# A change to a kernel

A Trainium2 kernel in Tile for eight cores. Each change is traced through the code before it is run; then its result is given, and at the end why.

## The inputs

From the reference program:

~~~python
D_MODEL = 1024
BATCH = 1
SEQ = 1024
DEPTH = 1
CHUNK = 64
Q_BLOCK = 128
SB_HEADS = 8
SB_HEAD_DIM = 64
SB_WIDTH = SB_HEADS * SB_HEAD_DIM
HG_HEADS = 4
HG_HEAD_DIM = 128
HG_WIDTH = HG_HEADS * HG_HEAD_DIM
N_BRANCH = 2
D_FF = 4 * D_MODEL
IN_COLS = 3 * SB_WIDTH + 4 * HG_WIDTH + N_BRANCH * D_MODEL
EPS = 1e-6
kernel_name = "hybrid_stickbreak_hgrn2_gated_merge"
_drawn_inputs = setup_float32
def setup_float32(seed: int = 0) -> dict:
    key = jax.random.key(0)
    ks = jax.random.split(key, 14)
    f32 = jnp.float32
    def nrm(k, shape, fan_in):
        return jax.random.normal(k, shape, f32) * (fan_in ** -0.5)
    return {
        "x": jax.random.normal(ks[0], (BATCH, SEQ, D_MODEL), f32),
        "norm1_g": 1.0 + 0.05 * jax.random.normal(ks[1], (DEPTH, D_MODEL), f32),
        "w_in": nrm(ks[2], (DEPTH, D_MODEL, IN_COLS), D_MODEL),
        "b_gate": 0.05 * jax.random.normal(ks[3], (DEPTH, N_BRANCH * D_MODEL), f32),
        "lb_logits": 0.5 * jax.random.normal(ks[4], (DEPTH + 1, HG_WIDTH), f32),
        "hg_norm_g": 1.0 + 0.05 * jax.random.normal(ks[5], (DEPTH, HG_WIDTH), f32),
        "w_o_sb": nrm(ks[6], (DEPTH, SB_WIDTH, D_MODEL), SB_WIDTH),
        "w_o_hg": nrm(ks[7], (DEPTH, HG_WIDTH, D_MODEL), HG_WIDTH),
        "w_out": nrm(ks[8], (DEPTH, D_MODEL, D_MODEL), D_MODEL),
        "norm2_g": 1.0 + 0.05 * jax.random.normal(ks[9], (DEPTH, D_MODEL), f32),
        "w_ff1": nrm(ks[10], (DEPTH, D_MODEL, D_FF), D_MODEL),
        "w_ff2": nrm(ks[11], (DEPTH, D_FF, D_MODEL), D_FF),
        "final_g": 1.0 + 0.05 * jax.random.normal(ks[12], (D_MODEL,), f32),
    }
def setup_float32(seed=0):
    import zlib
    import numpy as np
    out = dict(_drawn_inputs(seed))
    spreads = {}
    factors = {'b_gate': 6.422, 'lb_logits': 2.921, 'hg_norm_g': 3.533}
    for name, (base, spread) in spreads.items():
        noise = np.random.default_rng([zlib.crc32(name.encode()), seed]).standard_normal(out[name].shape)
        drawn = base * np.exp(spread * noise) if base else spread * noise
        out[name] = __import__('jax').numpy.asarray(drawn.astype(out[name].dtype))
    for name, factor in factors.items():
        out[name] = (out[name] * factor).astype(out[name].dtype)
    return out
def setup_inputs():
    return {k: jnp.asarray(v).astype(jnp.bfloat16) for k, v in setup_float32(0).items()}
~~~

## The kernel

This version passes the check below.

~~~python
from concourse import mybir
import concourse.bass as bass
from concourse.masks import make_identity, make_upper_triangular, make_lower_triangular
BF = mybir.dt.bfloat16
F = mybir.dt.float32
AF = mybir.ActivationFunctionType
ALU = mybir.AluOpType
EPS = 1e-6
GROUPS = [list(range(8))]
NEG = -30000.0
CLAMP = 80.0
BIG = 1.0e30
def input_shard_spec():
    return {"x": (None, ("core_a", "core_b", "hbm"), None)}
def kernel(tc, ins, outs):
    nc = tc.nc
    out = outs[0]
    x = ins["x"]
    w_in = ins["w_in"][0]
    pid = nc.partition_id()
    half = pid % 2
    hp = (pid // 2) * 2
    hd = pid // 2
    def sync_dep(later, earlier):
        tc.add_manual_dep(later.ins, earlier.ins.name, mybir.DependencyInfo(mybir.DependencyClass.Sync, mybir.DependencyReason.DATA), reason="pace")
    def order_dep(later, earlier):
        tc.add_manual_dep(later.ins, earlier.ins.name, mybir.DependencyInfo(mybir.DependencyClass.NoSync, mybir.DependencyReason.DATA), reason="order")
    import contextlib
    es = contextlib.ExitStack()
    per = es.enter_context(tc.sbuf_pool(name="per", bufs=1))
    psum = es.enter_context(tc.psum_pool(name="psum", bufs=1))
    def mm_bank(dt=F, n=512):
        return psum.tile([128, n], dt, tag="mm", bufs=2, name="mmb")
    def z_bank():
        return psum.tile([128, 512], F, tag="z", bufs=4, name="zb")
    W1 = per.tile([128, 8, 4096], BF, tag="W1", name="W1")
    WOS = per.tile([128, 4, 1024], BF, tag="WOS", name="WOS")
    WOH = per.tile([128, 4, 1024], BF, tag="WOH", name="WOH")
    WOUT = per.tile([128, 8, 1024], BF, name="WOUT")
    ident = per.tile([128, 128], BF, name="ident")
    identf = per.tile([128, 128], F, name="identf")
    ones = per.tile([128, 128], BF, name="ones")
    prmT = per.tile([128, 32], F, name="prmT")
    xT = per.tile([128, 8, 128], BF, name="xT")
    fgb = per.tile([128, 1024], BF, name="fgb")
    gT_all = per.tile([128, 2, 8, 128], BF, name="gT_all")
    oR = per.tile([128, 2, 4, 128], BF, name="oR")
    epst = per.tile([128, 1], F, name="epst")
    ph1 = tc.sbuf_pool(name="ph1", bufs=1)
    p1 = ph1.__enter__()
    apool = tc.sbuf_pool(name="att", bufs=1)
    ap = apool.__enter__()
    earlyA = tc.sbuf_pool(name="earlyA", bufs=1, side="right")
    pa = earlyA.__enter__()
    earlyB = tc.sbuf_pool(name="earlyB", bufs=1, side="right")
    pe = earlyB.__enter__()
    xnT = pa.tile([128, 8, 8, 128], BF, name="xnT")
    orecv = per.tile([128, 2, 8, 128], BF, name="orecv")
    st_all = per.tile([128, 8, 128], BF, name="st_all")
    ccm = tc.collective(replica_groups=GROUPS, shared_outs=[xnT[:], gT_all[:], orecv[:], st_all[:]], sems=6)
    cc = ccm.__enter__()
    nc.scalar.preload_act_table_set("natural_log_exp_and_others")
    xo = pa.tile([128, 1024], BF, name="xo")
    nc.sync.dma_start(out=xo[:], in_=x[0])
    prm = pa.tile([16, 128], BF, name="prm")
    nc.scalar.dma_start(out=prm[0:8, :], in_=ins["norm1_g"][0].rearrange("(a b) -> a b", b=128))
    nc.scalar.dma_start(out=prm[8:16, :], in_=ins["norm2_g"][0].rearrange("(a b) -> a b", b=128))
    wv3 = w_in.rearrange("(c p) f -> p c f", p=128)
    whi = pa.tile([128, 8, 128], BF, name="whi")
    wh = [pe.tile([128, 8, 128], BF, name="wh%d" % n) for n in range(3)] + [whi]
    wsb = pa.tile([128, 8, 192], BF, name="wsb")
    wg = pa.tile([128, 8, 2, 128], BF, name="wg")
    def load_wh(n):
        off = (1536, 2560, 3072, 2048)[n]
        return nc.sync.dma_start(out=wh[n][:], in_=wv3[:, :, bass.ds(hd * 128 + off, 128)])
    def load_sb(n):
        return nc.sync.dma_start(out=wsb[:, :, n * 64:(n + 1) * 64], in_=wv3[:, :, bass.ds(pid * 64 + n * 512, 64)])
    load_sb(0)
    load_sb(1)
    load_wh(0)
    load_sb(2)
    make_identity(nc, ident[:])
    make_identity(nc, identf[:])
    nc.vector.memset(ones[:], 1.0)
    nc.vector.memset(epst[:], EPS)
    pp = mm_bank(BF, 1024)
    nc.tensor.transpose(pp[:, 0:16], prm[:], ident[0:16, 0:16])
    nc.vector.tensor_copy(prmT[:, 0:16], pp[:, 0:16])
    g1T = prmT[:, 0:8]
    g2T = prmT[:, 8:16]
    xnm = pa.tile([128, 8, 128], BF, name="xnm")
    ss = p1.tile([128, 1], F, name="ss")
    nc.scalar.activation(xnm[:].rearrange("p c f -> p (c f)"), xo[:], AF.Square, accum_out=ss[:])
    rs = p1.tile([128, 1], F, name="rs")
    nc.scalar.activation(rs[:], ss[:], AF.Ln, scale=1.0 / 1024, bias=epst[:])
    nc.scalar.activation(rs[:], rs[:], AF.Exp, scale=-0.5)
    xn = pa.tile([128, 1024], BF, name="xn")
    nc.vector.tensor_scalar(xn[:], xo[:], rs[:], None, op0=ALU.mult)
    pt = mm_bank(BF, 1024)
    for c in range(8):
        nc.tensor.transpose(pt[:, c * 128:(c + 1) * 128], xn[:, c * 128:(c + 1) * 128], ident[:])
    for q in range(2):
        cs = slice(q * 4, q * 4 + 4)
        ev = nc.vector.tensor_tensor(xnm[:, cs, :], pt[:].rearrange("p (c f) -> p c f", f=128)[:, cs, :],
                                g1T[:, cs].unsqueeze(2).to_broadcast([128, 4, 128]), op=ALU.mult)
        inc = cc.remote_dma_broadcast_einops(xnT[:, cs, :, :], xnm[:, cs, :], remote_sem=cc.sems[q], repeat="R p c f -> S p c R f")
    loads = [load_wh(1), load_wh(2), load_wh(3)]
    sync_dep(loads[0], ev)
    for n in range(2):
        loads.append(nc.sync.dma_start(out=wg[:, :, n, :], in_=wv3[:, :, bass.ds(pid * 128 + 3584 + n * 1024, 128)]))
    prm2 = pa.tile([8, 128], BF, name="prm2")
    nc.vector.memset(prm2[:], 0.0)
    nc.gpsimd.dma_start(out=prm2[0:2, :], in_=ins["lb_logits"][:, bass.ds(hd * 128, 128)])
    nc.gpsimd.dma_start(out=prm2[2:4, :], in_=ins["b_gate"][0].rearrange("(a b) -> a b", b=1024)[:, bass.ds(pid * 128, 128)])
    nc.gpsimd.dma_start(out=prm2[4:5, :], in_=ins["hg_norm_g"][0:1, bass.ds(hd * 128, 128)])
    pp = mm_bank(BF, 1024)
    nc.tensor.transpose(pp[:, 0:8], prm2[:], ident[0:8, 0:8])
    nc.vector.tensor_copy(prmT[:, 16:24], pp[:, 0:8])
    lbd = p1.tile([128, 1], F, name="lbd")
    nc.vector.tensor_tensor(lbd[:], prmT[:, 16:17], prmT[:, 17:18], op=ALU.subtract)
    for q in range(2):
        cc.wait_inc(cc.sems[q], inc, acquire=[xnT[:, q * 4:q * 4 + 4, :, :]])
    pt2 = mm_bank(BF, 1024)
    for c in range(8):
        nc.tensor.transpose(pt2[:, c * 128:(c + 1) * 128], xo[:, c * 128:(c + 1) * 128], ident[:])
    nc.scalar.copy(xT[:].rearrange("p c f -> p (c f)"), pt2[:])
    ut = p1.tile([128, 128], BF, name="ut")
    make_upper_triangular(nc, ut[:], val=1.0, diag=False)
    negtri = p1.tile([128, 128], BF, name="negtri")
    make_lower_triangular(nc, negtri[:], val=-1.0, diag=True)
    negm = p1.tile([128, 128], BF, name="negm")
    make_lower_triangular(nc, negm[:], val=NEG, diag=True)
    negones = p1.tile([128, 128], BF, name="negones")
    nc.vector.memset(negones[:], -1.0)
    mb = p1.tile([128, 128], BF, name="mb")
    nc.gpsimd.memset(mb[:], 1.0)
    mb3 = mb[:].rearrange("p (n w) -> p n w", w=8)
    nc.gpsimd.affine_select(out=mb3, in_=mb3, pattern=[[-8, 16], [0, 8]], compare_op=ALU.is_ge, fill=0.0, base=0, channel_multiplier=1)
    nc.gpsimd.affine_select(out=mb3, in_=mb3, pattern=[[8, 16], [1, 8]], compare_op=ALU.is_ge, fill=0.0, base=0, channel_multiplier=-1)
    m8 = p1.tile([128, 128], BF, name="m8")
    nc.gpsimd.memset(m8[:], 0.0)
    m83 = m8[:].rearrange("p (n w) -> p n w", w=16)
    nc.gpsimd.memset(m83[:, :, 8:16], 1.0)
    nc.gpsimd.affine_select(out=m83, in_=m83, pattern=[[-16, 8], [0, 16]], compare_op=ALU.is_ge, fill=0.0, base=0, channel_multiplier=1)
    nc.gpsimd.affine_select(out=m83, in_=m83, pattern=[[16, 8], [0, 16]], compare_op=ALU.is_ge, fill=0.0, base=7, channel_multiplier=-1)
    par = p1.tile([128, 8], F, name="par")
    nc.gpsimd.memset(par[:], 0.0)
    nc.gpsimd.memset(par[:].rearrange("p (a b) -> p a b", b=2)[:, :, 1:2], 1.0)
    flO = p1.tile([128, 1], F, name="flO")
    nc.vector.tensor_copy(flO[:], par[:, bass.ds(pid, 1)])
    flE = p1.tile([128, 1], F, name="flE")
    nc.vector.tensor_scalar(flE[:], flO[:], -1.0, 1.0, op0=ALU.mult, op1=ALU.add)
    def load(dst, src, depth=4):
        d = nc.sync.dma_start(out=dst, in_=src)
        sync_dep(d, loads[-depth])
        loads.append(d)
    def stream(dst, src, piece):
        n = dst.shape[1]
        for a in range(0, n, piece):
            load(dst[:, a:a + piece, :], src[a * 128:(a + piece) * 128, :].rearrange("(a p) f -> p a f", p=128))
    load(fgb[:], ins["final_g"].rearrange("(a b) -> a b", a=1).to_broadcast([128, 1024]))
    stream(WOS, ins["w_o_sb"][0], 1)
    stream(WOH, ins["w_o_hg"][0], 1)
    stream(WOUT, ins["w_out"][0], 1)
    for a in range(8):
        for hh in range(4):
            load(W1[:, a, hh * 1024:(hh + 1) * 1024], ins["w_ff1"][0, a * 128:(a + 1) * 128, hh * 1024:(hh + 1) * 1024])
    xnf = xnT[:].rearrange("p c a f -> p c (a f)")
    QT = p1.tile([128, 1024], BF, name="QT")
    KT = p1.tile([128, 1024], BF, name="KT")
    nc.vector.memset(KT[64:128, :], 0.0)
    def proj_qk(hh):
        b = mm_bank()
        for c in range(8):
            nc.tensor.matmul(b[:], lhsT=wsb[:, c, 0:128], rhs=xnf[:, c, hh * 512:(hh + 1) * 512], start=(c == 0), stop=(c == 7))
        nc.scalar.activation(QT[:, hh * 512:(hh + 1) * 512], b[:], AF.Copy, scale=0.125)
        nc.vector.tensor_copy(KT[0:64, hh * 512:(hh + 1) * 512], b[64:128, :])
    proj_qk(1)
    osend = p1.tile([128, 2, 8, 128], BF, name="osend")
    nc.vector.memset(osend[:, 0], 0.0)
    incs, exps, pres, seq = [], [None], [], [None]
    Sz = [[p1.tile([128, 512], BF, name="Sx%d%d" % (g, j)) for j in range(2)] for g in range(2)]
    for g in range(2):
        for j in range(2):
            nc.vector.memset(Sz[g][j][:], 0.0)
    Ss = [Sz[0][0], Sz[1][0]]
    gsend = p1.tile([128, 2, 8, 128], BF, name="gsend")
    units = [(i, g) for i in range(7, -1, -1) for g in (1, 0) if i < 4 * (g + 1)]
    def pre():
        i, g = units[len(pres)]
        lo = max(0, i * 128 - g * 512)
        r = slice(lo, 512)
        qs = slice(g * 512 + lo, g * 512 + 512)
        z = z_bank()
        nc.tensor.matmul(z[:, r], lhsT=KT[:, i * 128:(i + 1) * 128], rhs=QT[:, qs], start=True, stop=True)
        e = ap.tile([128, 512], F, tag="ze", bufs=2, name="e")
        x_ = nc.scalar.activation(e[:, r], z[:, r], AF.Exp)
        if seq[0] is not None:
            order_dep(x_, seq[0])
        exps[0] = nc.scalar.activation(e[:, r], e[:, r], AF.Ln, bias=1.0)
        sp = ap.tile([128, 512], BF, tag="sp", bufs=4, name="sp")
        nc.vector.scalar_tensor_tensor(sp[:, r], e[:, r], 80.0, z[:, r], op0=ALU.min, op1=ALU.max)
        if i * 128 >= g * 512:
            nc.vector.tensor_tensor(sp[:, lo:lo + 128], sp[:, lo:lo + 128], ut[:], op=ALU.mult)
        pres.append((z, sp))
    for _ in range(4):
        pre()
    first_units = exps[0]
    vp = p1.tile([128, 8, 128], BF, name="vp")
    b = mm_bank()
    for tb in (7, 6, 5, 4, 3, 2, 1, 0):
        for c in range(8):
            nc.tensor.matmul(b[:, tb * 64:(tb + 1) * 64], lhsT=xnT[:, c, tb, :], rhs=wsb[:, c, 128:192], start=(tb == 7 and c == 0), stop=(c == 7), skip_group_check=True)
    b3 = b[:].rearrange("p (a f) -> p a f", f=64)
    nc.vector.tensor_scalar(vp[:, :, 0:64], b3, flE[:], None, op0=ALU.mult)
    nc.vector.tensor_scalar(vp[:, :, 64:128], b3, flO[:], None, op0=ALU.mult)
    xh = pe.tile([128, 8, 4, 128], BF, name="xh")
    for q in range(4):
        cs = slice(q * 2, q * 2 + 2)
        nc.vector.tensor_copy(xh[:, cs, :, :], xnT[:, cs, bass.ds(half * 4, 4), :])
    xhf = xh[:].rearrange("p c a f -> p c (a f)")
    lb = p1.tile([128, 1], F, name="lb")
    omlb = p1.tile([128, 1], F, name="omlb")
    for t_, sc_ in ((lb, -1.0), (omlb, 1.0)):
        nc.scalar.activation(t_[:], lbd[:], AF.Exp, scale=sc_)
        nc.vector.tensor_scalar(t_[:], t_[:], 1.0, None, op0=ALU.add)
        nc.vector.reciprocal(t_[:], t_[:])
    def proj_h(n):
        b = mm_bank()
        for c in range(8):
            nc.tensor.matmul(b[:], lhsT=wh[n][:, c, :], rhs=xhf[:, c, :], start=(c == 0), stop=(c == 7))
        return b
    pf = proj_h(0)
    sgf = pe.tile([128, 512], F, name="sgf")
    order_dep(nc.scalar.activation(sgf[:], pf[:], AF.Sigmoid), first_units)
    sgn = pe.tile([128, 512], BF, name="sgn")
    nc.scalar.activation(sgn[:], pf[:], AF.Sigmoid, scale=-1.0)
    kT = p1.tile([128, 512], BF, name="kT")
    nc.vector.tensor_scalar(kT[:], sgn[:], omlb[:], None, op0=ALU.mult)
    pq = proj_h(1)
    sgq = pe.tile([128, 512], BF, name="sgq")
    nc.scalar.activation(sgq[:], pq[:], AF.Sigmoid)
    qT = p1.tile([128, 512], BF, name="qT")
    nc.vector.tensor_tensor(qT[:], pq[:], sgq[:], op=ALU.mult)
    pg = proj_h(2)
    sgg = pe.tile([128, 512], BF, name="sgg")
    i_ = nc.scalar.activation(sgg[:], pg[:], AF.Sigmoid)
    last_sig = nc.scalar.preload_act_table_set("natural_log_exp_and_others")
    order_dep(last_sig, i_)
    ggT = p1.tile([128, 512], BF, name="ggT")
    nc.vector.scalar_tensor_tensor(ggT[:], pg[:], prmT[:, 20:21], sgg[:], op0=ALU.mult, op1=ALU.mult)
    seq[0] = last_sig
    proj_qk(0)
    iv = p1.tile([128, 4, 128], BF, name="iv")
    b = mm_bank()
    for tb in range(4):
        for c in range(8):
            last_proj = nc.tensor.matmul(b[:, tb * 128:(tb + 1) * 128], lhsT=xh[:, c, tb, :], rhs=whi[:, c, :], start=(tb == 0 and c == 0), stop=(c == 7), skip_group_check=True)
    nc.vector.tensor_copy(iv[:].rearrange("p a f -> p (a f)"), b[:])
    lf = pe.tile([128, 512], F, name="lf")
    i_ = nc.scalar.activation(lf[:], sgf[:], AF.Ln, scale=omlb[:], bias=lb[:])
    order_dep(i_, last_sig)
    Bx = p1.tile([128, 513], F, name="Bx")
    nc.gpsimd.memset(Bx[:, 0:1], 0.0)
    nc.vector.tensor_tensor_scan(Bx[:, 1:513], ones[:, 0:1].to_broadcast([128, 512]), lf[:], 0.0, op0=ALU.mult, op1=ALU.add)
    B = Bx[:, 1:513]
    earlyB.__exit__(None, None, None)
    wk = tc.sbuf_pool(name="wk", bufs=1, reuse_waits="tile")
    wp = wk.__enter__()
    def hgrn():
        sT = p1.tile([128, 4, 128], BF, name="sT")
        def expmul(args, src, name, clamp=None, scale=1.0):
            E = wp.tile([128, 512], BF, tag="E", bufs=3, name="E")
            order_dep(nc.scalar.activation(E[:], args, AF.Exp, scale=scale), last_sig)
            o = wp.tile([128, 512], BF, tag=name, name=name)
            nc.vector.tensor_tensor(o[:], E[:], src[:], op=ALU.mult)
            return o
        Bv = B.rearrange("p (n w) -> p n w", w=128)
        D = wp.tile([128, 512], F, tag="D", bufs=3, name="D")
        nc.gpsimd.tensor_tensor(D[:].rearrange("p (n w) -> p n w", w=128), Bv, Bv[:, :, 127:128].to_broadcast([128, 4, 128]), op=ALU.subtract)
        ki = expmul(D[:], kT, "ki", scale=-1.0)
        D = wp.tile([128, 512], F, tag="D", bufs=3, name="D")
        st = Bx[:, 0:512].rearrange("p (n w) -> p n w", w=128)[:, :, 0:1]
        nc.vector.tensor_tensor(D[:].rearrange("p (n w) -> p n w", w=128), Bv, st.to_broadcast([128, 4, 128]), op=ALU.subtract)
        qi = expmul(D[:], qT, "qi")
        qG = expmul(B, qT, "qG")
        dec = p1.tile([128, 4], F, name="dec")
        order_dep(nc.scalar.activation(dec[:], D[:].rearrange("p (n w) -> p n w", w=128)[:, :, 127], AF.Exp), last_sig)
        yield
        pk = mm_bank(BF, 1024)
        for c in range(4):
            nc.tensor.transpose(pk[:, c * 128:(c + 1) * 128], ki[:, c * 128:(c + 1) * 128], ident[:])
        kd = p1.tile([128, 512], BF, name="kd")
        nc.scalar.copy(kd[:], pk[:, 0:512])
        pkv = mm_bank()
        for c in range(4):
            nc.tensor.matmul(pkv[:, c * 128:(c + 1) * 128], lhsT=kd[:, c * 128:(c + 1) * 128], rhs=iv[:, c, :], start=(c == 0), stop=True, skip_group_check=True)
        S = p1.tile([128, 4, 128], F, name="S")
        Sb = p1.tile([128, 4, 128], BF, name="Sb")
        nc.vector.tensor_copy(S[:, 0, :], pkv[:, 0:128])
        for c in range(1, 4):
            nc.vector.scalar_tensor_tensor(S[:, c, :], S[:, c - 1, :], dec[:, c:c + 1], pkv[:, c * 128:(c + 1) * 128], op0=ALU.mult, op1=ALU.add)
        nc.vector.tensor_copy(Sb[:], S[:])
        inc = cc.remote_dma_broadcast_einops(st_all[:], Sb[:, 3, :], remote_sem=cc.sems[2], repeat="R p f -> S p R f")
        cc.wait_inc(cc.sems[2], inc, acquire=[st_all[:]])
        Sin = p1.tile([128, 128], BF, name="Sin")
        nc.vector.tensor_scalar(Sin[:], st_all[:, bass.ds(hp, 1), :].rearrange("p a f -> p (a f)"), flO[:], None, op0=ALU.mult)
        yield
        Xs = []
        for h in (64, 32, 16, 8):
            w = 2 * h
            n = 512 // w
            D = wp.tile([128, 512], F, tag="D", bufs=3, name="D")
            Bv = B.rearrange("p (n w) -> p n w", w=w)
            (nc.gpsimd if h in (32, 8) else nc.vector).tensor_tensor(D[:].rearrange("p (n w) -> p n w", w=w), Bv, Bv[:, :, h - 1:h].to_broadcast([128, n, w]), op=ALU.subtract)
            E = wp.tile([128, 512], BF, tag="E", bufs=3, name="E")
            Dv = D[:].rearrange("p (n w) -> p n w", w=w)
            Ew = E[:].rearrange("p (n w) -> p n w", w=w)
            order_dep(nc.scalar.activation(Ew[:, :, 0:h], Dv[:, :, 0:h], AF.Exp, scale=-1.0), last_sig)
            order_dep(nc.scalar.activation(Ew[:, :, h:w], Dv[:, :, h:w], AF.Exp), last_sig)
            X = wp.tile([128, 512], BF, tag="X%d" % h, name="X")
            Xv = X[:].rearrange("p (n w) -> p n w", w=w)
            Ev = E[:].rearrange("p (n w) -> p n w", w=w)
            nc.vector.tensor_tensor(Xv[:, :, 0:h], Ev[:, :, 0:h], kT[:].rearrange("p (n w) -> p n w", w=w)[:, :, 0:h], op=ALU.mult)
            nc.vector.tensor_tensor(Xv[:, :, h:w], Ev[:, :, h:w], qT[:].rearrange("p (n w) -> p n w", w=w)[:, :, h:w], op=ALU.mult)
            Xs.append(X)
            if h == 32:
                yield
        yield
        Bv = B.rearrange("p (n w) -> p n w", w=8)
        D = wp.tile([128, 512], F, tag="D", bufs=3, name="D")
        nc.vector.tensor_tensor(D[:].rearrange("p (n w) -> p n w", w=8), Bv, Bv[:, :, 3:4].to_broadcast([128, 64, 8]), op=ALU.subtract)
        nc.vector.tensor_scalar(D[:], D[:], CLAMP, -CLAMP, op0=ALU.min, op1=ALU.max)
        qb = expmul(D[:], qT, "qb")
        kb = expmul(D[:], kT, "kb", scale=-1.0)
        yield
        pb = mm_bank()
        for c in range(4):
            cs = slice(c * 128, (c + 1) * 128)
            nc.tensor.matmul(pb[:, cs], lhsT=kb[:, cs], rhs=qb[:, cs], start=(c == 0), stop=True, skip_group_check=True)
        t1 = wp.tile([128, 512], F, tag="D", bufs=3, name="t1")
        nc.vector.tensor_scalar(t1[:], pb[:], BIG, -BIG, op0=ALU.min, op1=ALU.max)
        t1b = wp.tile([128, 4, 128], BF, tag="E", bufs=3, name="t1b")
        nc.vector.tensor_tensor(t1b[:], t1[:].rearrange("p (c f) -> p c f", f=128), mb[:].unsqueeze(1).to_broadcast([128, 4, 128]), op=ALU.mult)
        p8 = mm_bank()
        for c in range(4):
            cs = slice(c * 128, (c + 1) * 128)
            nc.tensor.matmul(p8[:, cs], lhsT=Xs[3][:, cs], rhs=Xs[3][:, cs], start=(c == 0), stop=True, skip_group_check=True)
        t8 = wp.tile([128, 4, 128], BF, tag="E", bufs=3, name="t8")
        nc.vector.tensor_tensor(t8[:], p8[:].rearrange("p (c f) -> p c f", f=128), m8[:].unsqueeze(1).to_broadcast([128, 4, 128]), op=ALU.mult)
        nc.vector.tensor_tensor(sT[:], t1b[:], t8[:], op=ALU.add)
        yield
        for X, h in zip(Xs[:3], (64, 32, 16)):
            pl = mm_bank()
            for c in range(4):
                cs = slice(c * 128, (c + 1) * 128)
                nc.tensor.matmul(pl[:, cs], lhsT=X[:, cs], rhs=X[:, cs], start=(c == 0), stop=True, skip_group_check=True)
            plv = pl[:].rearrange("p (c f) -> p c f", f=128)
            for j in range(64 // h):
                s0 = j * 2 * h
                nc.vector.tensor_copy(sT[s0:s0 + h, :, s0 + h:s0 + 2 * h], plv[s0:s0 + h, :, s0 + h:s0 + 2 * h])
        yield
        po = mm_bank()
        for c in range(4):
            cs = slice(c * 128, (c + 1) * 128)
            nc.tensor.matmul(po[:, cs], lhsT=iv[:, c, :], rhs=sT[:, c, :], start=(c == 0), stop=False, skip_group_check=True)
            if c > 0:
                nc.tensor.matmul(po[:, cs], lhsT=Sb[:, c - 1, :], rhs=qi[:, cs], start=False, stop=False, skip_group_check=True)
        nc.tensor.matmul(po[:], lhsT=Sin[:], rhs=qG[:], start=False, stop=True, skip_group_check=True)
        osq = wp.tile([128, 512], BF, tag="E", bufs=3, name="osq")
        nc.scalar.activation(osq[:], po[:], AF.Square)
        pn = mm_bank()
        nc.tensor.matmul(pn[:], lhsT=ones[:], rhs=osq[:], start=True, stop=True)
        orr = wp.tile([128, 512], F, tag="D", bufs=3, name="orr")
        order_dep(nc.scalar.activation(orr[:], pn[:], AF.Ln, scale=1.0 / 128, bias=epst[:]), last_sig)
        nc.scalar.activation(orr[:], orr[:], AF.Exp, scale=-0.5)
        og = wp.tile([128, 512], F, tag="D", bufs=3, name="og")
        nc.vector.tensor_tensor(og[:], orr[:], ggT[:], op=ALU.mult)
        nc.vector.tensor_tensor(osend[:, 0, bass.ds(half * 4, 4), :], po[:].rearrange("p (c f) -> p c f", f=128), og[:].rearrange("p (c f) -> p c f", f=128), op=ALU.mult)
        inc_o = cc.remote_dma_broadcast_einops(orecv[:, 0], osend[:, 0], remote_sem=cc.sems[4], rearrange="R p S f -> S p R f")
        incs.append(inc_o)
        yield
    oT = [None, psum.tile([128, 512], F, tag="oT1", name="oT")]
    def attn():
        for u, (i, g) in enumerate(units):
            z, sp = pres[u]
            if oT[g] is None:
                oT[g] = psum.tile([128, 512], F, tag="oT0", name="oT")
            lo = max(0, i * 128 - g * 512)
            diag = i * 128 >= g * 512
            r = slice(lo, 512)
            nc.tensor.matmul(z[:, r], lhsT=negtri[:], rhs=sp[:, r], start=False, stop=False, skip_group_check=True)
            first = i == 4 * g + 3
            if diag:
                nc.tensor.matmul(z[:, lo:lo + 128], lhsT=ident[:], rhs=negm[:], start=False, stop=first, skip_group_check=True)
            if not first:
                lo2 = lo + 128 if diag else 0
                nc.tensor.matmul(z[:, lo2:512], lhsT=negones[:], rhs=Ss[g][:, lo2:512], start=False, stop=True, skip_group_check=True)
            wt = ap.tile([128, 512], BF, tag="wt", bufs=2, name="wt")
            exps[0] = nc.scalar.activation(wt[:, r], z[:, r], AF.Exp)
            if u < 4:
                order_dep(exps[0], last_sig)
            if i > 0:
                sn = Sz[g][1] if Ss[g] is Sz[g][0] else Sz[g][0]
                nc.vector.tensor_tensor(sn[:, r], Ss[g][:, r], sp[:, r], op=ALU.add)
                Ss[g] = sn
            nc.tensor.matmul(oT[g][:, r], lhsT=vp[:, i, :], rhs=wt[:, r], start=first, stop=(i == 0), skip_group_check=True)
            if len(pres) < len(units):
                pre()
            yield
    def gate(n, hh):
        b = psum.tile([128, 512], F, tag="oT0", name="gb")
        for c in range(8):
            m_ = nc.tensor.matmul(b[:], lhsT=wg[:, c, n, :], rhs=xnf[:, c, hh * 512:(hh + 1) * 512], start=(c == 0), stop=(c == 7))
            order_dep(m_, last_proj)
        nc.scalar.activation(gsend[:, n, hh * 4:hh * 4 + 4, :], b[:].rearrange("p (c f) -> p c f", f=128), AF.Identity, bias=prmT[:, 18 + n:19 + n])
    def gates():
        for n in range(2):
            for hh in range(2):
                gate(n, hh)
                if n == 1 and hh == 1:
                    incs.append(cc.remote_dma_broadcast_einops(gT_all[:], gsend[:], remote_sem=cc.sems[3], rearrange="R p n S f -> S p n R f"))
                yield
    gens = {"u": attn(), "h": hgrn(), "g": gates()}
    for step in "hugugughghuhuhuhuhu":
        next(gens[step])
    for gen in gens.values():
        for _ in gen:
            pass
    earlyA.__exit__(None, None, None)
    pw = es.enter_context(tc.sbuf_pool(name="pw", bufs=1, side="right", reuse_waits="tile"))
    W2a = pw.tile([128, 16, 1024], BF, name="W2a")
    stream(W2a, ins["w_ff2"][0][0:2048], 1)
    for g in range(2):
        nc.vector.tensor_copy(osend[:, 1, g * 4:g * 4 + 4, :], oT[g][:].rearrange("p (c f) -> p c f", f=128))
    inc_o = cc.remote_dma_broadcast_einops(orecv[:, 1], osend[:, 1], remote_sem=cc.sems[5], rearrange="R p S f -> S p R f")
    ov = orecv[:].rearrange("p n (a b) f -> p n a b f", b=2)
    cc.wait_inc(cc.sems[3], incs[0], acquire=[gT_all[:]])
    for n, sem in ((0, 4), (1, 5)):
        cc.wait_inc(cc.sems[sem], inc_o, acquire=[orecv[:, n]])
        nc.vector.tensor_tensor(oR[:, n], ov[:, n, :, 0, :], ov[:, n, :, 1, :], op=ALU.add)
    ccm.__exit__(None, None, None)
    wk.__exit__(None, None, None)
    apool.__exit__(None, None, None)
    ph1.__exit__(None, None, None)
    p2 = es.enter_context(tc.sbuf_pool(name="ph2", bufs=1))
    W2b = p2.tile([128, 16, 1024], BF, name="W2b")
    stream(W2b, ins["w_ff2"][0][2048:4096], 1)
    gS = gT_all
    for n in range(2):
        i_ = nc.scalar.activation(gS[:, n], gT_all[:, n], AF.Sigmoid)
        order_dep(i_, exps[0])
    order_dep(nc.scalar.preload_act_table_set("natural_log_exp_and_others"), i_)
    mT = p2.tile([128, 8, 128], BF, name="mT")
    def wo(W, n, jj, b):
        for j in range(4):
            for k in range(4):
                col = (jj * 4 + j) * 128
                nc.tensor.matmul(b[:, j * 128:(j + 1) * 128], lhsT=W[:, k, col:col + 128], rhs=oR[:, n, k, :], start=(j == 0 and k == 0), stop=(k == 3), skip_group_check=True)
        t = p2.tile([128, 512], BF, tag="mt%d" % n, bufs=2, name="t")
        nc.vector.tensor_tensor(t[:], b[:], gS[:, 1 - n, jj * 4:jj * 4 + 4, :].rearrange("p a f -> p (a f)"), op=ALU.mult)
        return t
    ts = [wo(WOH, 0, jj, z_bank()) for jj in range(2)]
    for jj in range(2):
        t = wo(WOS, 1, jj, z_bank())
        nc.vector.tensor_tensor(mT[:, jj * 4:jj * 4 + 4, :].rearrange("p a f -> p (a f)"), ts[jj][:], t[:], op=ALU.add)
    hT = p2.tile([128, 8, 128], F, name="hT")
    hg = p2.tile([128, 8, 128], BF, name="hg")
    for jj in range(2):
        b = mm_bank()
        for j in range(4):
            for k in range(8):
                col = (jj * 4 + j) * 128
                nc.tensor.matmul(b[:, j * 128:(j + 1) * 128], lhsT=WOUT[:, k, col:col + 128], rhs=mT[:, k, :], start=(j == 0 and k == 0), stop=(k == 7), skip_group_check=True)
        js = slice(jj * 4, jj * 4 + 4)
        nc.vector.tensor_tensor(hT[:, js, :], b[:].rearrange("p (c f) -> p c f", f=128), xT[:, js, :], op=ALU.add)
        nc.vector.tensor_tensor(hg[:, js, :], hT[:, js, :], g2T[:, js].unsqueeze(2).to_broadcast([128, 4, 128]), op=ALU.mult)
    aT = p2.tile([128, 32, 128], BF, name="aT")
    for m4 in range(8):
        b = z_bank()
        for j in range(4):
            for k in range(8):
                col = (m4 * 4 + j) * 128
                nc.tensor.matmul(b[:, j * 128:(j + 1) * 128], lhsT=W1[:, k, col:col + 128], rhs=hg[:, k, :], start=(j == 0 and k == 0), stop=(k == 7), skip_group_check=True)
        r = p2.tile([128, 512], F, tag="rl", bufs=2, name="r")
        nc.scalar.activation(r[:], b[:], AF.Relu)
        nc.vector.tensor_tensor(aT[:, m4 * 4:m4 * 4 + 4, :].rearrange("p a f -> p (a f)"), r[:], r[:], op=ALU.mult)
    h = per.tile([128, 1024], F, tag="WOS", name="h")
    for jj in range(2):
        b = mm_bank()
        for j in range(4):
            nc.tensor.transpose(b[:, j * 128:(j + 1) * 128], hT[:, jj * 4 + j, :], identf[:])
        nc.scalar.copy(h[:, jj * 512:(jj + 1) * 512], b[:])
    junk = p2.tile([128, 1024], BF, name="junk")
    s2 = p2.tile([128, 1], F, name="s2")
    nc.scalar.activation(junk[:], h[:], AF.Square, accum_out=s2[:])
    r2 = p2.tile([128, 1], F, name="r2")
    nc.scalar.activation(r2[:], s2[:], AF.Ln, scale=1.0 / 1024, bias=epst[:])
    nc.scalar.activation(r2[:], r2[:], AF.Exp, scale=-1.0)
    y = per.tile([128, 1024], F, tag="WOH", name="y")
    s3 = p2.tile([128, 2], F, name="s3")
    for hh in range(2):
        b = psum.tile([128, 512], F, tag="oT%d" % hh, name="yb")
        hs = slice(hh * 512, (hh + 1) * 512)
        for k in range(32):
            nc.tensor.matmul(b[:], lhsT=aT[:, k, :], rhs=(W2a if k < 16 else W2b)[:, k % 16, hs], start=(k == 0), stop=(k == 31))
        nc.vector.scalar_tensor_tensor(y[:, hs], b[:], r2[:], h[:, hs], op0=ALU.mult, op1=ALU.add)
        nc.scalar.activation(junk[:, hs], y[:, hs], AF.Square, accum_out=s3[:, hh:hh + 1])
    s4 = p2.tile([128, 1], F, name="s4")
    nc.vector.tensor_tensor(s4[:], s3[:, 0:1], s3[:, 1:2], op=ALU.add)
    r3 = p2.tile([128, 1], F, name="r3")
    nc.scalar.activation(r3[:], s4[:], AF.Ln, scale=1.0 / 1024, bias=epst[:])
    nc.scalar.activation(r3[:], r3[:], AF.Exp, scale=-0.5)
    yo = p2.tile([128, 1024], BF, name="yo")
    fin = per.tile([128, 8, 1024], BF, tag="W1", name="fin")
    with tc.collective(replica_groups=GROUPS, shared_outs=[fin[:]], sems=1) as cc:
        nc.vector.scalar_tensor_tensor(yo[:], y[:], r3[:], fgb[:], op0=ALU.mult, op1=ALU.mult)
        inc = cc.remote_dma_broadcast_einops(fin[:], yo[:], remote_sem=cc.sems[0], repeat="R p f -> S p R f")
        cc.wait_inc(cc.sems[0], inc, acquire=[fin[:]])
    nc.sync.dma_start(out=out[0].rearrange("(r p) f -> p r f", p=128), in_=fin[:])
    es.close()
~~~

## The check

Each version is built for the chip and then run in the instruction-level simulator with its race detector on. The run must end, and the outputs must be finite and agree with the reference within bounds. A version can fail by a data race, a semaphore race, a deadlock, NaN or inf, wrong values, a read of memory that it has not written, or a refusal by the build. The simulator fills memory that was never written with NaN and refuses most reads of bytes that still belong to an earlier tile. Tile gives a tile its slot at its first write; tiles of one tag take their slots in the order in which the code first writes them, while other ready work may be reordered; a deadlock over slots is found when the kernel is built.

## Change 1, to the kernel above

~~~diff
--- before.py
+++ after.py
@@ -1,5 +1,7 @@
 from concourse import mybir
 import concourse.bass as bass
+from concourse.libnrt import get_dma_mask_from_physical, logical_to_physical_core_id
+from concourse.replica_groups import CoreAddress
 from concourse.masks import make_identity, make_upper_triangular, make_lower_triangular
 BF = mybir.dt.bfloat16
 F = mybir.dt.float32
@@ -38,11 +40,9 @@
     WOH = per.tile([128, 4, 1024], BF, tag="WOH", name="WOH")
     WOUT = per.tile([128, 8, 1024], BF, name="WOUT")
     ident = per.tile([128, 128], BF, name="ident")
-    identf = per.tile([128, 128], F, name="identf")
     ones = per.tile([128, 128], BF, name="ones")
     prmT = per.tile([128, 32], F, name="prmT")
     xT = per.tile([128, 8, 128], BF, name="xT")
-    fgb = per.tile([128, 1024], BF, name="fgb")
     gT_all = per.tile([128, 2, 8, 128], BF, name="gT_all")
     oR = per.tile([128, 2, 4, 128], BF, name="oR")
     epst = per.tile([128, 1], F, name="epst")
@@ -80,7 +80,6 @@
     load_wh(0)
     load_sb(2)
     make_identity(nc, ident[:])
-    make_identity(nc, identf[:])
     nc.vector.memset(ones[:], 1.0)
     nc.vector.memset(epst[:], EPS)
     pp = mm_bank(BF, 1024)
@@ -108,14 +107,15 @@
     sync_dep(loads[0], ev)
     for n in range(2):
         loads.append(nc.sync.dma_start(out=wg[:, :, n, :], in_=wv3[:, :, bass.ds(pid * 128 + 3584 + n * 1024, 128)]))
-    prm2 = pa.tile([8, 128], BF, name="prm2")
+    prm2 = pa.tile([16, 128], BF, name="prm2")
     nc.vector.memset(prm2[:], 0.0)
     nc.gpsimd.dma_start(out=prm2[0:2, :], in_=ins["lb_logits"][:, bass.ds(hd * 128, 128)])
     nc.gpsimd.dma_start(out=prm2[2:4, :], in_=ins["b_gate"][0].rearrange("(a b) -> a b", b=1024)[:, bass.ds(pid * 128, 128)])
     nc.gpsimd.dma_start(out=prm2[4:5, :], in_=ins["hg_norm_g"][0:1, bass.ds(hd * 128, 128)])
+    nc.gpsimd.dma_start(out=prm2[8:16, :], in_=ins["final_g"].rearrange("(a b) -> a b", b=128))
     pp = mm_bank(BF, 1024)
-    nc.tensor.transpose(pp[:, 0:8], prm2[:], ident[0:8, 0:8])
-    nc.vector.tensor_copy(prmT[:, 16:24], pp[:, 0:8])
+    nc.tensor.transpose(pp[:, 0:16], prm2[:], ident[0:16, 0:16])
+    nc.vector.tensor_copy(prmT[:, 16:32], pp[:, 0:16])
     lbd = p1.tile([128, 1], F, name="lbd")
     nc.vector.tensor_tensor(lbd[:], prmT[:, 16:17], prmT[:, 17:18], op=ALU.subtract)
     for q in range(2):
@@ -158,7 +158,6 @@
         n = dst.shape[1]
         for a in range(0, n, piece):
             load(dst[:, a:a + piece, :], src[a * 128:(a + piece) * 128, :].rearrange("(a p) f -> p a f", p=128))
-    load(fgb[:], ins["final_g"].rearrange("(a b) -> a b", a=1).to_broadcast([128, 1024]))
     stream(WOS, ins["w_o_sb"][0], 1)
     stream(WOH, ins["w_o_hg"][0], 1)
     stream(WOUT, ins["w_out"][0], 1)
@@ -475,6 +474,16 @@
         js = slice(jj * 4, jj * 4 + 4)
         nc.vector.tensor_tensor(hT[:, js, :], b[:].rearrange("p (c f) -> p c f", f=128), xT[:, js, :], op=ALU.add)
         nc.vector.tensor_tensor(hg[:, js, :], hT[:, js, :], g2T[:, js].unsqueeze(2).to_broadcast([128, 4, 128]), op=ALU.mult)
+    sqh = orecv[:, 0]
+    bst = mm_bank()
+    for jj in range(2):
+        js = slice(jj * 4, jj * 4 + 4)
+        nc.scalar.activation(sqh[:, js, :], hT[:, js, :], AF.Square)
+    for j in range(8):
+        nc.tensor.matmul(bst[:, 0:128], lhsT=ones[:], rhs=sqh[:, j, :], start=(j == 0), stop=(j == 7))
+    rb = p2.tile([128, 1, 128], F, name="rb")
+    nc.scalar.activation(rb[:, 0, :], bst[:, 0:128], AF.Ln, scale=1.0 / 1024, bias=epst[:])
+    nc.scalar.activation(rb[:], rb[:], AF.Exp, scale=-0.5)
     aT = p2.tile([128, 32, 128], BF, name="aT")
     for m4 in range(8):
         b = z_bank()
@@ -482,40 +491,55 @@
             for k in range(8):
                 col = (m4 * 4 + j) * 128
                 nc.tensor.matmul(b[:, j * 128:(j + 1) * 128], lhsT=W1[:, k, col:col + 128], rhs=hg[:, k, :], start=(j == 0 and k == 0), stop=(k == 7), skip_group_check=True)
-        r = p2.tile([128, 512], F, tag="rl", bufs=2, name="r")
-        nc.scalar.activation(r[:], b[:], AF.Relu)
-        nc.vector.tensor_tensor(aT[:, m4 * 4:m4 * 4 + 4, :].rearrange("p a f -> p (a f)"), r[:], r[:], op=ALU.mult)
-    h = per.tile([128, 1024], F, tag="WOS", name="h")
-    for jj in range(2):
-        b = mm_bank()
-        for j in range(4):
-            nc.tensor.transpose(b[:, j * 128:(j + 1) * 128], hT[:, jj * 4 + j, :], identf[:])
-        nc.scalar.copy(h[:, jj * 512:(jj + 1) * 512], b[:])
-    junk = p2.tile([128, 1024], BF, name="junk")
-    s2 = p2.tile([128, 1], F, name="s2")
-    nc.scalar.activation(junk[:], h[:], AF.Square, accum_out=s2[:])
-    r2 = p2.tile([128, 1], F, name="r2")
-    nc.scalar.activation(r2[:], s2[:], AF.Ln, scale=1.0 / 1024, bias=epst[:])
-    nc.scalar.activation(r2[:], r2[:], AF.Exp, scale=-1.0)
-    y = per.tile([128, 1024], F, tag="WOH", name="y")
-    s3 = p2.tile([128, 2], F, name="s3")
-    for hh in range(2):
-        b = psum.tile([128, 512], F, tag="oT%d" % hh, name="yb")
-        hs = slice(hh * 512, (hh + 1) * 512)
-        for k in range(32):
-            nc.tensor.matmul(b[:], lhsT=aT[:, k, :], rhs=(W2a if k < 16 else W2b)[:, k % 16, hs], start=(k == 0), stop=(k == 31))
-        nc.vector.scalar_tensor_tensor(y[:, hs], b[:], r2[:], h[:, hs], op0=ALU.mult, op1=ALU.add)
-        nc.scalar.activation(junk[:, hs], y[:, hs], AF.Square, accum_out=s3[:, hh:hh + 1])
-    s4 = p2.tile([128, 1], F, name="s4")
-    nc.vector.tensor_tensor(s4[:], s3[:, 0:1], s3[:, 1:2], op=ALU.add)
-    r3 = p2.tile([128, 1], F, name="r3")
-    nc.scalar.activation(r3[:], s4[:], AF.Ln, scale=1.0 / 1024, bias=epst[:])
-    nc.scalar.activation(r3[:], r3[:], AF.Exp, scale=-0.5)
-    yo = p2.tile([128, 1024], BF, name="yo")
-    fin = per.tile([128, 8, 1024], BF, tag="W1", name="fin")
-    with tc.collective(replica_groups=GROUPS, shared_outs=[fin[:]], sems=1) as cc:
-        nc.vector.scalar_tensor_tensor(yo[:], y[:], r3[:], fgb[:], op0=ALU.mult, op1=ALU.mult)
-        inc = cc.remote_dma_broadcast_einops(fin[:], yo[:], remote_sem=cc.sems[0], repeat="R p f -> S p R f")
-        cc.wait_inc(cc.sems[0], inc, acquire=[fin[:]])
-    nc.sync.dma_start(out=out[0].rearrange("(r p) f -> p r f", p=128), in_=fin[:])
+        r = p2.tile([128, 4, 128], F, tag="rl", bufs=2, name="r")
+        nc.vector.scalar_tensor_tensor(r[:], b[:].rearrange("p (c f) -> p c f", f=128), 0.0, rb[:].to_broadcast([128, 4, 128]), op0=ALU.max, op1=ALU.mult)
+        nc.scalar.activation(aT[:, m4 * 4:m4 * 4 + 4, :], r[:], AF.Square)
+    fin = per.tile([64, 2, 8, 1024], BF, tag="W1", name="fin")
+    ccm = tc.collective(replica_groups=GROUPS, shared_outs=[fin[:]], sems=2)
+    cc = ccm.__enter__()
+    cc.wait_entry_barrier(synchronizes=[fin[:]])
+    def gather(hf):
+        for arm in tc.SwitchCoreId([mybir.EngineType.Pool, mybir.EngineType.SP], n=128):
+            r = arm.logical % 8
+            base = arm.logical - r
+            dst = logical_to_physical_core_id(base, 0)
+            if r:
+                peer = CoreAddress.from_physical(dst)
+                cc.remote_dma(fin[:, hf, r, :], fin[:, hf, 0, :], remote_sem=cc.sems[hf], pid=peer.pnc, routing_id=peer.rid,
+                              dma_engine_mask=get_dma_mask_from_physical(arm.pa.phys, dst))
+            else:
+                total = sum(bin(get_dma_mask_from_physical(logical_to_physical_core_id(base + k, 0), dst)).count("1") for k in range(1, 8))
+                cc.wait_inc(cc.sems[hf], total, acquire=[fin[:, hf]])
+                nc.sync.dma_start(out=out[0].rearrange("(r h p) f -> h p r f", h=2, p=64)[hf], in_=fin[:, hf])
+    for hf in range(2):
+        ts = slice(hf * 64, hf * 64 + 64)
+        yT = p2.tile([128, 8, 64], F, tag="yT", bufs=2, name="yT")
+        sqy = p2.tile([128, 8, 64], BF, tag="sqy", bufs=2, name="sqy")
+        for jj in range(2):
+            b = z_bank()
+            for j in range(4):
+                col = (jj * 4 + j) * 128
+                for k in range(32):
+                    nc.tensor.matmul(b[:, j * 64:(j + 1) * 64], lhsT=(W2a if k < 16 else W2b)[:, k % 16, col:col + 128], rhs=aT[:, k, ts], start=(j == 0 and k == 0), stop=(k == 31), skip_group_check=True)
+            js = slice(jj * 4, jj * 4 + 4)
+            nc.vector.tensor_tensor(yT[:, js, :], b[:, 0:256].rearrange("p (c f) -> p c f", f=64), hT[:, js, ts], op=ALU.add)
+            nc.scalar.activation(sqy[:, js, :], yT[:, js, :], AF.Square)
+        bs = mm_bank()
+        for j in range(8):
+            nc.tensor.matmul(bs[:, 0:64], lhsT=ones[:], rhs=sqy[:, j, :], start=(j == 0), stop=(j == 7))
+        nc.vector.tensor_tensor(yT[:], yT[:], prmT[:, 24:32].unsqueeze(2).to_broadcast([128, 8, 64]), op=ALU.mult)
+        ry = p2.tile([128, 1, 64], F, tag="ry", bufs=2, name="ry")
+        nc.scalar.activation(ry[:, 0, :], bs[:, 0:64], AF.Ln, scale=1.0 / 1024, bias=epst[:])
+        nc.scalar.activation(ry[:], ry[:], AF.Exp, scale=-0.5)
+        yo = p2.tile([128, 8, 64], BF, tag="yo", bufs=1, name="yo")
+        pt = mm_bank(BF, 1024)
+        for jj in range(2):
+            js = slice(jj * 4, jj * 4 + 4)
+            nc.vector.tensor_tensor(yo[:, js, :], yT[:, js, :], ry[:].to_broadcast([128, 4, 64]), op=ALU.mult)
+            for j in range(jj * 4, jj * 4 + 4):
+                nc.tensor.transpose(pt[0:64, j * 128:(j + 1) * 128], yo[:, j, :], ident[:])
+        nc.scalar.copy(fin[:, hf, 0, 0:512], pt[0:64, 0:512])
+        nc.vector.tensor_copy(fin[:, hf, 0, 512:1024], pt[0:64, 512:1024])
+        gather(hf)
+    ccm.__exit__(None, None, None)
     es.close()
~~~

### Trace

1. The hunks, in the diff's order.
   - Imports: three names for physical core ids and DMA masks.
   - `identf` and `fgb` are dropped, along with identf's initialiser and fgb's load.
   - `prm2` grows from 8 to 16 rows. `final_g` goes to rows 8:16, and the transpose and copy widen to `prmT[:, 16:32]`.
   - New block: squares of `hT` into `orecv[:, 0]`, a ones matmul into an `mm` bank, and `rb`.
   - FF1 evacuation: `r` gets DVE max/mult, then ACT Square into `aT`.
   - Tail: `h`, `y`, `junk` and the broadcast are removed. FF2 is computed transposed in two 64-token halves with `yT`, `sqy`, `ry`, `yo` and `pt`. `fin` becomes [64,2,8,1024] under tag `W1`. A collective with 2 semaphores gathers to one core.

2. Dropped names. `identf[:]` was read only by the removed `hT` transposes, and `fgb` only by the removed final multiply. The removed load was one link of the `loads` chain. After the hunk, `loads` holds 3 + 2 = 5 entries, so the first WOS piece finds `loads[-4]`. Closed.

3. `prm2`. The memset covers 16 rows before the DMAs. Rows 0:5 and 8:16 are then written by four DMAs, tracked by Tile. The transpose uses K=16 with `ident[0:16, 0:16]` and gives 16 columns. Row 8+c becomes column 24+c, so `prmT[p, 24+c]` = final_g[c*128+p]. `prmT` has 32 columns, so the end is exact. Columns 16:21 keep their old meaning. Closed.

4. `sqh = orecv[:, 0]`. Could a late remote write land here? `cc.wait_inc(cc.sems[4], ...)` with `acquire=[orecv[:, n]]` precedes the `oR` add and collective exit. The tile lives in `per`, so the storage is still allocated. The local write follows the add's read through `oR`, `wo`, `mT` and `hT`, besides Tile's own tracking. Size is 8*128 bf16, and the ACT writes go in two halves before the eight matmuls. Closed by the wait.

5. `rb`. The matmul with `ones` sums squares over 128 features, and eight accumulations give 1024 features per token on every partition. Ln with scale 1/1024 and eps, then Exp at -0.5, gives the reciprocal root. `rb` [128,1,128] is broadcast over four chunks. The old code squared relu and multiplied by `r2`, which is Exp at -1.0 of the same Ln. The new code squares relu(b)*rb, so the algebra is equal. The DVE instruction has one PSUM input `b` and one SBUF input, which respects the Trainium skill's PSUM page on a single PSUM tensor input. Both fp32 operands begin at partition 0. Closed.

6. FF2. First trip hf=0, jj=0, j=0: `start` is true only at k=0, clearing the bank's bits, and k=1..31 accumulate in columns 0:64. At j=1, k=0, `start` is false, but the bits of columns 64:128 are clear, so it overwrites, as the PSUM page states. Last trip hf=1, jj=1, j=3: col = 896, columns 192:256. The lhsT row is feature k*128+p of W2, matching `aT[p, k, t]`. Output partition is a model feature, the same layout as `hT[:, js, ts]`, so the residual add is right. `ts` rebinds an old list that has no later reader.

7. Final norm. `sqy` is taken from `yT` before the in-place gain multiply, so WAR order is tracked and the variance is ungained. `bs` sums eight chunks. `ry` is broadcast over [128,4,64]. Transpose of `yo[:, j, :]` is [128,64] against `ident` [128,128], giving [64,128] at columns j*128, 2048 bytes of bf16 in total, one bank. Output dtype equals input dtype.

8. Does ACT copying `pt[0:64, 0:512]` while DVE copies 512:1024 collide? They share bank and quadrants, and the skill says even read against read collides. They are reads of one tile, and Tile's bank tracker serializes two engines on one bank within a tensor. Closed. Bank count: `mm` 2, `z` 4, `oT0`, `oT1`: eight. `oT*` merely lose users.

9. Space in phase 2, bytes per partition. `per`: W1 65536, WOS 8192, WOH 8192, WOUT 16384, ident and ones 512, prmT 128, xT 2048, gT_all 4096, oR 2048, epst 32 padded, orecv 4096, st_all 2048: 113312. `pw`: 32768. `ph2`: W2b 32768, mT 2048, mt0/mt1 4096, hT 4096, hg 2048, rb 512, aT 8192, rl 4096, yT 4096, sqy 2048, ry 512, yo 1024: 65536. Total 211616 against about 212992 (the skill's approximate 208 KiB): 1376 left. `fin` needs 2*8*1024*2 = 32768, inside W1's 65536. It fits, if narrowly; phase 1 shrinks by 2560.

10. `fin` reuse. Can a peer write core 0's `fin` before core 0 has finished reading `W1`? The first write under tag `W1` waits for release after the last FF1 matmul, and `cc.wait_entry_barrier(synchronizes=[fin[:]])` stands before every `remote_dma`. The barrier's internals are not printed, but it names the right bytes.

11. Gather, by core. Core 3 writes its transposed rows to its own `fin[:, hf, 0]` and sends them to `fin[:, hf, 3]` on core `base`. Core 0 fills slot 0 locally. Slots 1..7 are written once each, by distinct senders. The read of `fin[:, 0]` for the output and incoming writes to `fin[:, 1]` are disjoint. Slot 0's producers, ACT and DVE, precede the switch through Tile's dependencies.

12. Semaphores. hf=0 uses `cc.sems[0]` and hf=1 `cc.sems[1]`, so a wait cannot be met by the other half. `total` sums mask bit counts for k=1..7 toward the same `dst`, and each sender uses the mask of its own pair. A wait for the full sum covers all seven. Whether one masked engine adds exactly one is unprinted; the skill's count of one per participating engine agrees with it.

13. Deadlock? Core 0 blocks in the hf=0 arm until seven senders have sent. The senders need only the entry barrier and their own compute, never core 0's hf=1 work. Core 0's hf=1 gather comes later on Pool/SP. No cycle appears. The weight loads on SP feed the FF2 whose result the switch needs, so they cannot stand behind it.

14. Output. `"(r h p) f -> h p r f"` with h=2, p=64 places token r*128+hf*64+p, matching `aT[:, k, ts]` of core r. Both sides are [64,8,1024]. Only the group's core 0 now writes `out`, whereas formerly every core did. Which cores' `out` is compared is not printed; core 0's copy is complete.

15. Weighing. No printed line yields a certain fault. The riskiest new access is the peers' write into `fin[:, hf, r, :]` on core 0, closed by `wait_entry_barrier` before and `cc.wait_inc(..., total, acquire=[fin[:, hf]])` after. The remaining risks are the increment count, the single-core output and the 1376 spare bytes. The forecast is a pass.

Verdict before the run: it passes the check (chance of passing: 70 in 100).

### Result

The version passed the check.

## Why change 1 passed

A near version read memory that it had not written, or went out of bounds:

~~~text
concourse.bass_interp.WorkerFailure: Worker process crashed during simulation: 3 (exit code 1), 4 (exit code 1), 7 (exit code 1), 8 (exit code 1)
Worker 3 raised RuntimeError: Attempt to read data for sbuf tensor fin_1354 (id: 157) accessed memory that's potentially conflicting with
- W1_107 (line 38, id: 6)
(The other workers' errors are in this exception's `raised`, and on stderr.)
~~~

From that version to this one:

~~~diff
--- before.py
+++ after.py
@@ -500,5 +500,5 @@
     cc.wait_entry_barrier(synchronizes=[fin[:]])
     def gather(hf):
-        for arm in tc.SwitchCoreId([mybir.EngineType.Pool], n=128):
+        for arm in tc.SwitchCoreId([mybir.EngineType.Pool, mybir.EngineType.SP], n=128):
             r = arm.logical % 8
             base = arm.logical - r
@@ -511,4 +511,5 @@
                 total = sum(bin(get_dma_mask_from_physical(logical_to_physical_core_id(base + k, 0), dst)).count("1") for k in range(1, 8))
                 cc.wait_inc(cc.sems[hf], total, acquire=[fin[:, hf]])
+                nc.sync.dma_start(out=out[0].rearrange("(r h p) f -> h p r f", h=2, p=64)[hf], in_=fin[:, hf])
     for hf in range(2):
         ts = slice(hf * 64, hf * 64 + 64)
@@ -541,5 +542,4 @@
         nc.vector.tensor_copy(fin[:, hf, 0, 512:1024], pt[0:64, 512:1024])
         gather(hf)
-        nc.sync.dma_start(out=out[0].rearrange("(r h p) f -> h p r f", h=2, p=64)[hf], in_=fin[:, hf])
     ccm.__exit__(None, None, None)
     es.close()
~~~

Only core `base` of each group receives the gather. On the other seven, local code writes just `fin[:, hf, 0]`, through `nc.scalar.copy(fin[:, hf, 0, 0:512], ...)` and the `nc.vector.tensor_copy` after it; their slots 1 to 7 never get data. A read of all of `fin[:, hf]` is therefore legal on core `base` alone.

The version keeps it there: the `else:` arm, taken when `r` is 0, holds both `cc.wait_inc(cc.sems[hf], total, acquire=[fin[:, hf]])` and `nc.sync.dma_start(... in_=fin[:, hf])`. The wait by default executes nothing itself, but this later read of the acquired buffer waits for the arm's count. `mybir.EngineType.SP` in the `SwitchCoreId` list goes with a store issued on `nc.sync` inside the arm.

The near version issued the same store after `gather(hf)`, on every core. Padding the count at the join brings no bytes. Worker 3's message reports a read of `fin_1354` that may conflict with `W1_107`; `fin` shares tag `W1`, so the unwritten slots still held FF1 weights. The message does not name the reading instruction, but the code leaves only the store: the other read of `fin`, the `remote_dma` source, covers only the written slot 0, and the version with the store moved into the `else:` arm passed. The rule that decides is the check's own: the simulator refuses most reads of bytes that still belong to an earlier tile, and it refused this store's.

On a chip. No chip run of this version is shown, and a pass in the simulator leaves that open.

The trace in hindsight. Steps 11 and 12 carried the pass: local slot 0, slots 1 to 7 from seven senders, one full count. The deciding fact appears only as a doubt in step 14, "Only the group's core 0 now writes `out`"; the trace never says that the other cores lack slots 1 to 7 and so must not read them. Step 13 is false in "Core 0 blocks in the hf=0 arm": `cc.wait_inc` executes nothing and holds no engine; only the store that reads `fin[:, hf]` waits. Step 9's sum recounts to 113312 + 32768 + 65536 = 211616, leaving 1376. Step 10 rested on an unprinted barrier, step 12 on an unprinted increment count, step 14 on which outputs are compared; the pass settles these three for the simulator.

To carry over. When a broadcast to all cores becomes a gather to one, check that every read of slots that only the gather fills stands in the receiving core's arm, since on the other cores those slots still hold the earlier tile's bytes.
